# A change to a kernel

A Trainium2 kernel in raw Bass. Each change is traced through the code before it is run; then its result is given, and at the end why.

## The inputs

From the reference program:

~~~python
D_MODEL = 1024
BATCH = 1
SEQ = 128
DEPTH = 2
DEC_BATCH = 1
DEC_SEQ = 128
PAST_LEN = 128
GRID_W = 64
HEAD_DIM = 64
A_HEADS = 6
A_KV_HEADS = 2
A_GROUP = A_HEADS // A_KV_HEADS
WINDOW = 128
B_HEADS = 4
B_DK = 64
B_DV = 64
CHUNK = 64
F_BIAS = 3.0
C_HEADS = 6
C_Q_RANK = 256
C_KV_RANK = 128
C_NOPE = 64
C_ROPE = 32
C_QK = C_NOPE + C_ROPE
C_V = 64
A_Q = A_HEADS * HEAD_DIM
A_KV = A_KV_HEADS * HEAD_DIM
B_QK = B_HEADS * B_DK
B_V = B_HEADS * B_DV
C_OUT = C_HEADS * C_V
D_MIX = A_Q + B_V + C_OUT
IN_SIZES = (A_Q, A_KV, A_KV, B_QK, B_QK, B_V, B_V, 4 * B_HEADS, C_Q_RANK, C_KV_RANK, C_ROPE)
IN_SPLITS = tuple(sum(IN_SIZES[:i + 1]) for i in range(len(IN_SIZES) - 1))
D_IN = sum(IN_SIZES)
D_FF = 2816
N_EXPERTS = 8
TOP_K = 2
D_FF_EXPERT = 3584
N_DENSE = (DEPTH + 1) // 2
N_MOE = DEPTH // 2
Q_BLOCK = 128
ROPE_THETA = 10000.0
EPS = 1e-6
NEG_INF = -1e30
kernel_name = 'hybrid_diffusion_swa_mlstm_mla_step'
~~~

The reference program's inputs, by name, type and shape:

~~~text
x_prompt: float32 [1, 128, 1024]
x_sample: float32 [1, 128, 1024]
c: float32 [1, 1024]
cache_swa_k: float32 [1, 2, 128, 2, 64]
cache_swa_v: float32 [1, 2, 128, 2, 64]
cache_mla_ckv: float32 [1, 2, 128, 128]
cache_mla_krope: float32 [1, 2, 128, 32]
state_mlstm_C: float32 [1, 2, 2, 4, 64, 64]
state_mlstm_n: float32 [1, 2, 2, 4, 64]
state_mlstm_m: float32 [1, 2, 2, 4]
c_ctx: float32 [1024]
ada_w: float32 [2, 1024, 6144]
ada_b: float32 [2, 6144]
norm1_g: float32 [2, 1024]
norm2_g: float32 [2, 1024]
w_in: float32 [2, 1024, 2096]
a_qn_g: float32 [2, 64]
a_kn_g: float32 [2, 64]
a_sink: float32 [2, 6]
b_gate_b: float32 [2, 16]
b_hn_g: float32 [2, 64]
c_qa_g: float32 [2, 256]
c_kva_g: float32 [2, 128]
c_wuq: float32 [2, 256, 576]
c_wukv: float32 [2, 128, 768]
c_qn_g: float32 [2, 96]
c_kn_g: float32 [2, 96]
w_out: float32 [2, 1024, 1024]
ffn_w1: float32 [1, 1024, 2816]
ffn_w3: float32 [1, 1024, 2816]
ffn_w2: float32 [1, 2816, 1024]
moe_router: float32 [1, 1024, 8]
moe_w1: float32 [1, 8, 1024, 3584]
moe_w3: float32 [1, 8, 1024, 3584]
moe_w2: float32 [1, 8, 3584, 1024]
~~~

## The kernel

This version passes the check below. Parts that the changes do not touch are left out, as marked.

~~~python
import concourse.bass as bass
from concourse import mybir
from contextlib import ExitStack
import numpy as np
D = 1024
TOK = 128
DEPTH = 2
KD = D // 128
HD = 64
A_H, A_KV, A_G = 6, 2, 3
B_H = 4
C_H, C_NOPE, C_ROPE, C_V = 6, 64, 32, 64
C_QK = C_NOPE + C_ROPE
# ... lines 14 to 17 left out
EPS = 1e-6
GRID_W, THETA, BIG = 64, 10000.0, 1e30
IN_CUTS = [0, 420, 840, 1260, 1680, D_IN]
FF = 256
N_FF = D_FF // FF
FE = 1024
N_FE = -(-D_FFE // FE)
WIDE = [min(FE, D_FFE - FE * f) for f in range(N_FE)]
PIECES = [w // 256 for w in WIDE]
SLOT, N_SLOT = 2048, 7
PER_EXPERT = 3 * sum(PIECES)
# ... lines 29 to 40 stand in the diff
_at = 0
for _n, _w in (("ident", 128), ("s_le_t", 128), ("s_ge_t", 128), ("s_lt_t", 128), ("iota", 128),
               ("mask", 256), ("cosA", 32), ("sinA", 32), ("cosC", 16), ("sinC", 16), ("iota8", 8)):
    CONST[_n] = (_at, _at + _w)
    _at += _w
# ... lines 46 to 48 left out
for _n, _w in (("a_qn_g", 64), ("a_kn_g", 64), ("c_qa_g", 256), ("c_kva_g", 128), ("c_qn_g", 96), ("c_kn_g", 96),
               ("b_hn_g", 64), ("b_gate_b", 16), ("a_sink", 6), ("m0", 8)):
# ... lines 51 to 73 left out
def build_program(nc, I, O):
    f32, i32, u32, f32r = mybir.dt.float32, mybir.dt.int32, mybir.dt.uint32, mybir.dt.float32r
    ALU, ACT, AX = mybir.AluOpType, mybir.ActivationFunctionType, mybir.AxisListType
    ctx = ExitStack()
    with ctx:
# ... lines 79 to 96 left out
        gcol = sb("gcol", [C_QK, DEPTH, 4])
# ... lines 98 to 110 left out
        bias = sb("bias", [128, 2, 512])
# ... lines 112 to 118 left out
        PS = ctx.enter_context(nc.psum_tensor("PS", [128, 8, 512], f32))
        def K(name, rows=128):
            return cst[0:rows, CONST[name][0]:CONST[name][1]]
        def G(l, name):
            return gain[:, l, GAIN[name][0]:GAIN[name][1]]
        def R(s, a, n, parts=128):
            return scr[0:parts, s, a:a + n]
        def SM(s, a, n, parts=128):
            return small[0:parts, s, a:a + n]
        def bank(b, n=512, parts=128, a=0):
            return PS[0:parts, b, a:a + n]
        def banks(b, n, parts=128):
            return PS[0:parts, :, :].rearrange("p b n -> p (b n)")[:, b * 512:b * 512 + n]
# ... lines 132 to 135 left out
        SQ, QK, QKT, VC = 0, 1728, 3456, 5760
# ... lines 137 to 154 left out
        def sig_(s):
            return xr[:, s, 520:776]
        def h8_(s):
# ... lines 158 to 165 stand in the diff
            a = SLOT * (N_HI + i % n_lo)
            return parts[:, a:a + SLOT]
        a_hi = parts[:, 0:SLOT].rearrange("p (k t) -> p k t", k=KD)
# ... lines 169 to 193 left out
        def c_(s, name, n=None):
            a, w = cols[name]
            return SM(s, a, n or w)
# ... lines 197 to 199 left out
        def add(words, src, **dims):
            n = len(loads)
            dst = slot(n, words).rearrange("p (a c) -> p a c", **dims)
            loads.append((dst, [(dst, src)]))
            return n
        def add_up(f, half):
            n = len(loads)
            dst = slot(n).rearrange("p (a c) -> p a c", a=4)
# ... lines 208 to 213 left out
        EARLY = 1
# ... lines 215 to 219 left out
        def in_load(l, s, n, half):
            c0, c1 = IN_CUTS[n:n + 2]
# ... lines 222 to 229 left out
        def first_ada_load(i):
            n = len(loads)
            dst = slot(n).rearrange("p (k t c) -> p k t c", k=2, t=2)
# ... lines 233 to 246 left out
        g_ada, early_of, g_after_1 = EARLY, [], []
# ... lines 248 to 306 left out
                return (2, 3, 0, 4, 7)[n]
            return (6 if s else 0) + n % 2 if l else 2 + 4 * s + n % 2
        def ada_banks(g):
# ... lines 310 to 316 stand in the diff
            if f:
                expert_order += [("w2", f - 1, i) for i in range(PIECES[f - 1])]
        expert_order += [("w2", N_FE - 1, i) for i in range(PIECES[N_FE - 1])]
# ... lines 320 to 324 left out
        slot_used = sem("slot_used")
# ... lines 326 to 331 left out
        state_out = [sem("state_out0"), sem("state_out1")]
# ... lines 333 to 351 left out
        Q = {n: sem(n) for n in names}
# ... lines 353 to 356 left out
        def _(sp):
            for n, (_, pieces) in enumerate(loads):
# ... lines 359 to 363 left out
                for dst, src in pieces:
                    sp.dma_start(dst, src).then_inc(slot_full[n % N_SLOT], 16)
            def expert_loads(e, it):
                for j, (kind, f, i) in enumerate(expert_order):
                    n = W0 + j
                    if kind == "w2":
                        r0 = FE * f + 256 * i
# ... lines 371 to 375 left out
                    dst = slot(n).rearrange("p (a c) -> p a c", a=src.shape[1])
# ... lines 377 to 379 left out
                    sp.dma_start(dst, src).then_inc(slot_full[n % N_SLOT], 16)
# ... lines 381 to 389 left out
            for l in range(DEPTH):
                sp.wait_ge(out_sem[l], 16 * 4)
                sp.wait_ge(state_out[l], 16 * 3)
# ... lines 393 to 395 left out
        def _(pool):
            for l in range(DEPTH):
                if l == 0:
                    pool.wait_ge(slot_full[first["ada", 0, 6] % N_SLOT], full_at[first["ada", 0, 6]])
                else:
                    pool.wait_ge(Q["h_ready"], 5)
                def load(dst, src, **how):
                    pool.dma_start(dst, src, **how).then_inc(small_in[l], 16)
# ... lines 404 to 413 left out
                for par in range(2):
                    for d in range(2):
                        dst = C0n0[64 * par:64 * par + 64, l, d, :, :]
# ... lines 417 to 424 left out
            for l in range(DEPTH):
                u = 2 * l
                def store(dst, src, s=out_sem[l], **how):
                    pool.dma_start(dst, src, **how).then_inc(s, 16)
                pool.wait_ge(Q["h_ready"], 10 * l + 5)
# ... lines 430 to 443 left out
                for j in range(2):
# ... lines 445 to 449 left out
                    for s in range(2):
                        pool.dma_start(gate[:, s, j, :], MOD[l, j, s:s + 1, D * j:D * j + D].broadcast_to([128, D])).then_inc(gate_in, 16)
# ... lines 452 to 481 left out
        def _(pe):
            mm, tr = nc.tensor.matmul, nc.tensor.transpose
            def wait(name, v):
                pe.wait_ge(Q[name], v)
# ... lines 486 to 496 left out
            def T(out, src):
                k = src.shape[0]
                return tr(out, src, ident[0:k, 0:k])
            pe.wait_ge(first_in, 16 * N_FIRST)
            T(bank(0, 2 * KD), crow[:, :])
            T(bank(1, 4 * KD), ngrow[:, :]).then_inc(setup_T, 1)
# ... lines 503 to 511 left out
            def columns_of(g):
                wait("modrow_ready", g + 1)
                if g:
                    wait("turned_out", g)
                for c in range(4):
                    last = T(bank(ada_banks(g)[1], 128, a=128 * c), modrow[:, g % 2, 128 * c:128 * c + 128])
                last.then_inc(Q["turned"], 1)
# ... lines 519 to 525 stand in the diff
                    columns_of(g)
                    g += 1
                    yield
# ... lines 529 to 578 left out
            def in_proj(l, s):
                norm_done(l, 0, s)
                for n in range(5):
                    c = IN_CUTS[n + 1] - IN_CUTS[n]
                    if n >= 2:
                        wait("h_ready", 10 * l + 5 * s + n - 1)
                    for half in range(2):
                        w = weights(first["in", l, s, n, half])
                        for k in range(4):
                            last = mm(bank(in_bank(l, s, n), c), xnT[:, s, 4 * half + k, :], w[:, k, :],
                                      start=(half == 0 and k == 0), stop=(half == 1 and k == 3))
                        last.then_inc(slot_used, 1)
# ... lines 591 to 597 stand in the diff
                        last = mm(bank(b0 + hi // 3 * 2 + a // 512, 128, a=a % 512), qT(hi), kT(hi, kt),
                                  start=True, stop=True)
# ... lines 600 to 613 stand in the diff
                        last = mm(bank(b0 + 3, HD, a=HD * hi), pT[:, 128 * i:128 * i + 128], v(hi, kt),
                                  start=(kt == 0), stop=(kt == n_kt - 1))
                last.then_inc(Q["O" + X], 1)
                yield
# ... lines 618 to 624 stand in the diff
                b0 = 4 * s
                for r in range(3):
                    T(bank(b0, 128, a=128 * r), qk[:, 128 * r:128 * r + 128])
                if s == 0:
                    last = T(bank(b0, 128, a=384), ka_out[:, :])
                else:
                    T(bank(b0, 128, a=384), qk[:, 384:512])
                    last = T(bank(b0 + 1, 128), ctx_k[:, l, :])
# ... lines 633 to 647 left out
            def group_B(l, s):
                u = 2 * l + s
                b0 = 4 * s
# ... lines 651 to 681 left out
                if s == 0:
# ... lines 683 to 686 left out
                    mm(out[:, :, 4:8], to_all(ident[:, 0:1]), m16[:, :, 4:8], start=True, stop=True).then_inc(Q["last_mm"], 1)
# ... lines 688 to 694 left out
                if s == 1:
                    for c in range(8):
                        hh, d = c % 4, c // 4
                        p0 = 64 * (hh % 2)
                        last = mm(bank(b0 + 3 * (hh % 2), 65, a=65 * (2 * d + hh // 2)), head(0, hh),
                                  C0n0[p0:p0 + 64, l, d, hh // 2, :], start=True, stop=True)
                else:
                    wait("kw_ready", l + 1)
                    kw = R(0, KW, 512)
                    for c in range(8):
                        last = mm(bank(b0 if c >= 4 else b0 + 3, 65, parts=64, a=65 * (c % 4)),
                                  kw[:, 64 * c:64 * c + 64], v1[:, c % 4, :], start=True, stop=True)
                last.then_inc(Q["num_mm"], 1)
# ... lines 708 to 718 stand in the diff
                if s == 0:
                    last = T(bank(b0 + 3, 128, a=256), ckv_out[:, :])
                else:
                    T(bank(b0 + 3, 128, a=256), c_lat[:, 512:640])
                    last = T(bank(b0 + 3, 128, a=384), ctx_ckv[:, l, :])
# ... lines 724 to 730 stand in the diff
                        last = mm(bank(b0 + n, 288), t[:, 128 * k:128 * k + 128], uq[:, k, 288 * n:288 * n + 288],
                                  start=(k == 0), stop=(k == 1))
                last.then_inc(slot_used, 1)
                for n in range(2):
                    last = mm(bank(b0 + 2 + n, 384), t[:, 256:384], ukv[:, 0, 384 * n:384 * n + 384], start=True, stop=True)
                last.then_inc(slot_used if s == 0 else Q["C_mm"], 1)
                yield
                if s == 1:
                    wait("C_heads", u + 1)
                    for n in range(2):
                        last = mm(bank(b0 + 2 + n, 384), t[:, 384:512], ukv[:, 0, 384 * n:384 * n + 384],
                                  start=True, stop=True)
                    last.then_inc(slot_used, 1)
# ... lines 744 to 750 stand in the diff
                yield
                wait("TC1_a", u + 1)
                wait("TC1_d", u + 1)
                if s == 1:
                    for i in range(16, nh):
# ... lines 756 to 773 stand in the diff
                wait("oT_d", 2 * l + s + 1)
                if s == 1:
                    wait("turned_out", early_of[l])
                t = oT(s)
                for i in range(4):
                    n, half = i // 2, i % 2
# ... lines 780 to 786 stand in the diff
            def mixer(l, ada):
                pieces = {"i1": in_proj(l, 1), "a": ada, "o0": out_proj(l, 0),
                          "A0": group_A(l, 0), "B0": group_B(l, 0), "C0": group_C(l, 0),
                          "A1": group_A(l, 1), "B1": group_B(l, 1), "C1": group_C(l, 1)}
                for token in PLAN[l]:
                    if token in pieces:
                        next(pieces[token])
            def dense_ffn():
                def up(f, half, s):
                    hi, lo = split_weights(first["up", f, half])
# ... lines 797 to 812 left out
                def down(f, streams=(0, 1)):
                    hi, lo = split_weights(first["w2", f])
# ... lines 815 to 854 left out
            def routing():
# ... lines 856 to 861 left out
                mm(bank(3, 8, a=16), ones, sel[1], start=False, stop=True).then_inc(Q["pos_mm"], 1)
            def experts():
# ... lines 864 to 883 left out
                def expert(it, final):
# ... lines 885 to 890 left out
                    def up(kind, f):
# ... lines 892 to 895 left out
                        for i in range(PIECES[f]):
                            if f == 0 and kind == "w1" and i in (0, PIECES[0] // 2):
                                wait_it("xe_ready", 2, 1 + (i > 0))
                            hi, lo = expert_weights((kind, f, i), per)
# ... lines 900 to 913 left out
                    def down(f, pieces):
# ... lines 915 to 919 left out
                        for i in pieces:
                            hi, lo = expert_weights(("w2", f, i), 2)
# ... lines 922 to 993 left out
        def _(act):
            A = nc.scalar.activation
            chain = [0]
            def wait(name, v):
                act.wait_ge(Q[name], v)
            def link(ins):
                chain[0] += 1
                ins.then_inc(act_chain, 1)
                act.wait_ge(act_chain, chain[0])
            for dst, src, s in ((crow[0:KD, :], I["c_ctx"].rearrange("(k p) -> k p", p=128), first_in),
# ... lines 1004 to 1008 left out
                act.dma_start(dst, src).then_inc(s, 16)
# ... lines 1010 to 1027 left out
            def split_hi(n):
                act.wait_ge(slot_full[n % N_SLOT], full_at[n])
                act.wait_ge(slot_used, hi_after[n] + 1)
                A(hi_part[n], slot(n), ACT.Copy).then_inc(hi_ready, 1)
# ... lines 1032 to 1045 left out
            def norm(l, j, s):
# ... lines 1047 to 1051 left out
                A(xr[:, s, :], x[:, s, :], ACT.Square, accum_out=c_(s, "ssq")).then_inc(Q["ssq_ready"], 1)
            def norm_out(l, j, s):
# ... lines 1054 to 1059 left out
                for k in range(4):
                    last = A(xnT[:, s, k, :], bank(4 * s, 128, a=128 * k), ACT.Identity,
                             scale=modS[:, j, k, s:s + 1], bias=modT[:, 2 * j, k, s:s + 1])
                last.then_inc(Q["xnT_a"], 1)
                if nu in (2, 3):
# ... lines 1065 to 1067 left out
                    act.wait_ge(state_out[0], 16 * 3)
                    A(a_hi[:, 0:4, 128 * s:128 * s + 128], xnT[:, s, 0:4, :], ACT.Copy).then_inc(Q["xs_hi"], 1)
            def in_proj(l, s):
                for n in range(5):
                    yield
                    summed(act, first["in", l, s, n, 1])
                    c0, c1 = IN_CUTS[n:n + 2]
                    A(h[:, s, c0:c1], bank(in_bank(l, s, n), c1 - c0), ACT.Copy).then_inc(Q["h_ready"], 1)
# ... lines 1076 to 1095 stand in the diff
                u = 2 * l + s
                wait("TA", u + 1)
                n = 512 + 128 * s
                A(R(s, QKT, n), banks(4 * s, n), ACT.Copy).then_inc(Q["TA_ready"], 1)
                yield
                yield from softmax(l, s, "A", HD ** -0.5, 1 + s)
            def gates_B(l, s):
# ... lines 1103 to 1105 left out
                A(expl, expl, ACT.Ln, bias=1.0).then_inc(Q["log_ready"], 1)
            def group_B(l, s):
                u = 2 * l + s
                wait("bc_T", u + 1)
                A(R(s, QKT, 512), bank(4 * s + 1), ACT.Copy).then_inc(Q["qkB_T"], 1)
# ... lines 1111 to 1117 left out
                A(sig_(s), h[:, s, BO:BO + 256], ACT.Exp, scale=-1.0).then_inc(Q["E_ready"], 1)
                yield
                if s == 0:
                    wait("ws_arg", l + 1)
                    A(c_(0, "ws"), c_(0, "ws"), ACT.Exp).then_inc(Q["ws_ready"], 1)
                yield
                if s == 0:
                    wait("num_mm", u + 1)
                    st = R(0, ST, 520, 64)
                    A(st[:, 0:260], bank(3, 260, 64), ACT.Copy)
                    A(st[:, 260:520], bank(0, 260, 64), ACT.Copy).then_inc(Q["state_copied"], 1)
# ... lines 1129 to 1151 stand in the diff
                    return A(dst, src[:, :, :, C_NOPE:128], ACT.Copy)
# ... lines 1153 to 1177 stand in the diff
            def mixer(l, ada):
                pieces = {"i1": in_proj(l, 1), "a": ada, "o0": out_proj(l, 0),
                          "A0": group_A(l, 0), "B0": group_B(l, 0), "C0": group_C(l, 0),
                          "A1": group_A(l, 1), "B1": group_B(l, 1), "C1": group_C(l, 1)}
                for token in PLAN[l]:
                    if token in pieces:
                        next(pieces[token])
                    elif token == "g1":
# ... lines 1186 to 1189 left out
            def dense_ffn():
                act.wait_ge(zeros_ready, 4)
                for f in range(N_FF):
                    for b in range(3 * f, min(3 * f + 3, 2 * N_EXP + 1)):
                        act.dma_start(XY[b].rearrange("p (a c) -> p a c", a=8),
                                      zeros[:, :].unsqueeze(1).broadcast_to([128, 8, 128])).then_inc(zero_put, 16)
# ... lines 1196 to 1212 left out
            def routing():
                wait("gap_ready", 1)
                a = cols["e2"][0]
                A(small[:, :, a:a + 1], small[:, :, a:a + 1], ACT.Exp).then_inc(Q["gap_exp"], 1)
                rows_back(1)
            def rows_back(s):
                wait("xn_T", s + 1)
                A(xr[:, s, 0:512], bank(4 * s), ACT.Copy).then_inc(Q["xn_a"], 1)
            def expert_hi(it, j, first=False):
# ... lines 1222 to 1225 left out
                A(w_hi(j), slot(n), ACT.Copy).then_inc(hi_ready, 1)
# ... lines 1227 to 1231 left out
            def experts():
# ... lines 1233 to 1236 left out
                def expert(it, final):
                    def wait_it(name, per, v):
                        act.wait_ge(Q[name], it * per + v)
                    def turned(f):
# ... lines 1241 to 1243 left out
                        A(t_hi[:, 0:WIDE[f]], banks(6, WIDE[f]), ACT.Copy).then_inc(Q["e_hT_hi"], 1)
                    def silu(f):
# ... lines 1246 to 1248 left out
                        A(hid_e[:, 0:WIDE[f]], banks(0, WIDE[f]), ACT.Silu).then_inc(Q["e_silu"], 1)
                    for j, (kind, f, i) in list(enumerate(expert_order))[AHEAD:]:
# ... lines 1251 to 1253 left out
                        if j == AHEAD + 2:
                            act.wait_ge(slot_used, it * PER_EXPERT + W0)
                            act.wait_ge(y_put, it * 16 + 16)
                            A(y_e[:, 0:512], bank(4), ACT.Copy).then_inc(Q["y_a"], 1)
                        if final and j == AHEAD + 8:
                            act.wait_ge(y_put, last * 16 + 32)
                            A(n_done, ident[:, 0:1], ACT.Copy).then_inc(Q["y_all"], 1)
# ... lines 1261 to 1277 left out
                A(hotT, bank(2, 256), ACT.Copy).then_inc(Q["hotT_ready"], 1)
# ... lines 1279 to 1321 left out
        def _(dve):
            v = nc.vector
            TT, TS, STT, RED = v.tensor_tensor, v.tensor_scalar, v.scalar_tensor_tensor, v.tensor_reduce
            chain = [0]
            def wait(name, n):
                dve.wait_ge(Q[name], n)
            def link(ins):
                chain[0] += 1
                ins.then_inc(dve_chain, 1)
                dve.wait_ge(dve_chain, chain[0])
            def rsqrt(s, n):
                def col(name):
                    a = cols[name][0]
                    return small[:, :, a:a + n] if s is None else c_(s, name, n)
                y, t, w, half = col("rs"), col("tmp"), col("var"), col("bits")
                if n == 1:
                    TS(half, w, -0.5, None, ALU.mult)
                link(TS(y.bitcast(i32), w.bitcast(i32), -0.5, float(0x5F3759DF), ALU.mult, ALU.add))
                for _ in range(3):
                    if n == 1:
                        link(TS(t, y, y, half, ALU.mult, ALU.mult))
                        link(TS(y, t, 1.5, y, ALU.add, ALU.mult))
                    else:
                        link(TT(t, y, y, ALU.mult))
                        link(STT(t, t, -0.5, w, ALU.mult, ALU.mult))
                        link(STT(y, t, 1.5, y, ALU.add, ALU.mult))
                return y
# ... lines 1349 to 1352 left out
            v.memset(bias[:, :, :], 0.0).then_inc(zeros_ready, 1)
# ... lines 1354 to 1358 left out
            def split_lo(n):
# ... lines 1360 to 1362 left out
                TT(lo_part[n], slot(n), hi_part[n].bitcast(f32), ALU.subtract).then_inc(split_done, 1)
            def rows_out(g):
# ... lines 1365 to 1370 left out
                TT(modrow[:, g % 2, :], bank(ada_banks(g)[0]), bias[:, g % 2, :], ALU.add).then_inc(Q["modrow_ready"], 1)
            def first_out(half):
# ... lines 1373 to 1375 left out
                TT(modrow[:, 0, r], bank(6, 256), bias[:, 0, r], ALU.add).then_inc(Q["modrow_ready" if half else "rows_h"], 1)
# ... lines 1377 to 1388 left out
            def columns_out(g):
# ... lines 1390 to 1396 left out
                if i != 1:
# ... lines 1398 to 1400 left out
                    STT(modS[:, j, :, :], modT[:, 2 * j + 1, :, :], 1.0, gains_l, ALU.add, ALU.mult).then_inc(Q["mod_ready"], 1)
# ... lines 1402 to 1416 left out
            def norm(l, j, s):
# ... lines 1418 to 1421 left out
                TS(xr[:, s, :], x[:, s, :], r, None, ALU.mult).then_inc(Q["xr_ready"], 1)
            def norm_out(l, j, s):
# ... lines 1424 to 1430 left out
                if nu in (2, 3):
# ... lines 1432 to 1436 left out
                    TT(a_lo[:, :, t], xnT[:, s, :, :], a_hi[:, :, t].bitcast(f32), ALU.subtract).then_inc(Q["xs_ready"], 1)
            def rope(x_, out, cos, sin, n, half, tmp):
                x1, x2 = x_[:, :, 0:half], x_[:, :, half:2 * half]
                c = cos.unsqueeze(1).broadcast_to([128, n, half])
                s_ = sin.unsqueeze(1).broadcast_to([128, n, half])
                TT(tmp[0], x1, c, ALU.mult)
                TT(tmp[1], x2, s_, ALU.mult)
                TT(tmp[2], x1, s_, ALU.mult)
                link(TT(tmp[3], x2, c, ALU.mult))
                TT(out[:, :, 0:half], tmp[0], tmp[1], ALU.subtract)
                return TT(out[:, :, half:2 * half], tmp[2], tmp[3], ALU.add)
# ... lines 1448 to 1477 stand in the diff
                a8 = h[:, s, 0:512]
                link(TT(R(s, SQ, 512), a8, a8, ALU.mult))
                link(RED(c_(s, "tmp", 8), R(s, SQ, 512).rearrange("p (h d) -> p h d", h=8), AX.X, ALU.add))
                link(TS(c_(s, "var", 8), c_(s, "tmp", 8), 1.0 / HD, EPS, ALU.mult, ALU.add))
                r = rsqrt(s, 8)
                link(TT(R(s, SQ, 512).rearrange("p (h d) -> p h d", h=8), a8.rearrange("p (h d) -> p h d", h=8),
                        r.unsqueeze(2).broadcast_to([128, 8, HD]), ALU.mult))
                qg = G(l, "a_qn_g").unsqueeze(1).broadcast_to([128, 3, HD])
                kg = G(l, "a_kn_g").unsqueeze(1).broadcast_to([128, 2, HD])
# ... lines 1487 to 1507 left out
            def gates_B(l, s):
                wait("h_ready", 10 * l + 5 * s + 4)
                link(TT(c_(s, "g16"), h[:, s, BG:BG + 16], G(l, "b_gate_b"), ALU.add))
                STT(two(s, "absf"), gates_of(s, 1), -1.0, gates_of(s, 1), ALU.mult, ALU.max).then_inc(Q["absf_ready"], 1)
# ... lines 1512 to 1515 left out
            def log_gates_B(l, s):
                wait("log_ready", 2 * l + s + 1)
                STT(two(s, "lf"), gates_of(s, 1), 0.0, two(s, "expl"), ALU.min, ALU.subtract).then_inc(Q["lf_ready"], 1)
            def group_B(l, s):
# ... lines 1520 to 1523 left out
                TT(two(s, "u"), gates_of(s, 0), bank(4 * s, 8).rearrange("p (d h) -> p d h", d=2), ALU.subtract).then_inc(Q["u_ready"], 1)
# ... lines 1525 to 1544 left out
                if s == 0:
                    wait("last_mm", l + 1)
                    TT(c_(0, "ws"), c_(0, "u"), bank(0, 8, a=288), ALU.subtract).then_inc(Q["ws_arg"], 1)
# ... lines 1548 to 1580 left out
                last.then_inc(Q["num_read"], 1)
                wait("num_read", u + 1)
# ... lines 1583 to 1609 left out
            def norms_C(l, s):
                u = 2 * l + s
                wait("h_ready", 10 * l + 5 * s + 5)
# ... lines 1613 to 1617 left out
                link(TS(c_(s, "var")[:, 1:2], c_(s, "tmp")[:, 1:2], 1.0 / C_KVR, EPS, ALU.mult, ALU.add))
                r = rsqrt(s, 2)
                STT(cq_(s), lat[:, 0:256], r[:, 0:1], G(l, "c_qa_g"), ALU.mult, ALU.mult)
                STT(ckv_out[:, :] if s == 0 else c_lat[:, 512:640], lat[:, 256:384], r[:, 1:2], G(l, "c_kva_g"),
                    ALU.mult, ALU.mult).then_inc(Q["cn_ready"], 1)
            def group_C(l, s):
                u = 2 * l + s
                yield
# ... lines 1626 to 1636 stand in the diff
                    TT(tail[:, 0:6, :], tail[:, 0:6, :], G(l, "c_qn_g")[:, C_NOPE:].unsqueeze(1).broadcast_to([128, 6, C_ROPE]), ALU.mult)
# ... lines 1638 to 1652 stand in the diff
            def residual(l, j, s, n, src, tmp):
                xs = x[:, s, 512 * n:512 * n + 512]
                link(TT(tmp, src, gate[:, s, j, 512 * n:512 * n + 512], ALU.mult))
                last = TT(xs, xs, tmp, ALU.add)
                if n == 1:
                    last.then_inc(Q["x_done"], 1)
                    wait("x_done", 4 * l + 2 * j + s + 1)
                else:
# ... lines 1661 to 1667 stand in the diff
            def residuals(l, s):
                for n in range(2):
# ... lines 1670 to 1676 stand in the diff
                          "A0": group_A(l, 0), "B0": group_B(l, 0), "C0": group_C(l, 0),
                          "A1": group_A(l, 1), "B1": group_B(l, 1), "C1": group_C(l, 1)}
                for token in PLAN[l]:
                    if token in pieces:
                        next(pieces[token])
                    elif token == "n1":
                        norms_A(l, 1)
                    elif token == "g1":
# ... lines 1685 to 1717 left out
            def routing():
# ... lines 1719 to 1731 left out
                TT(two("e2", 1), v8[:, :, 1:2], v8[:, :, 0:1], ALU.subtract).then_inc(Q["gap_ready"], 1)
# ... lines 1733 to 1735 left out
                i1, i2 = two("if", 1), two("if", 2)[:, :, 1:2]
# ... lines 1737 to 1759 left out
            def expert_lo(it, j, first=False):
# ... lines 1761 to 1763 left out
                TT(w_lo(j, 3), slot(W0 + j), w_hi(j).bitcast(f32), ALU.subtract).then_inc(split_done, 1)
            def expert_x(it):
                for half in range(2):
                    dve.wait_ge(Q["xe_hi"], it * 2 + (half + 1))
                    k = slice(4 * half, 4 * half + 4)
                    TT(xe_lo[:, k, :].rearrange("p k t -> p (k t)"), bank(2 + half),
                       xe_hi[:, k, :].rearrange("p k t -> p (k t)").bitcast(f32), ALU.subtract).then_inc(Q["xe_ready"], 1)
            def experts():
# ... lines 1772 to 1784 left out
                v.memset(banks(4, 1024), 0.0).then_inc(Q["zeroed"], 1)
# ... lines 1786 to 1814 left out
                def expert(it, final):
# ... lines 1816 to 1821 left out
                    def gated(f):
                        wait_it("e_silu", N_FE, f + 1)
                        summed(dve, W0 + expert_at["w3", f, PIECES[f] - 1], it)
                        TT(hid_e[:, 0:WIDE[f]], hid_e[:, 0:WIDE[f]], banks(2, WIDE[f]), ALU.mult).then_inc(Q["e_hid"], 1)
# ... lines 1826 to 1875 left out
            for l in range(DEPTH):
# ... lines 1877 to 1891 left out
                dve.wait_ge(state_out[l], 16 * 3)
# ... lines 1893 to 1933 left out
~~~

## The check

Each version is built for the chip and then run in the instruction-level simulator with its race detector on. The run must end, and the outputs must be finite and agree with the reference within bounds. A version can fail by a data race, a semaphore race, a deadlock, NaN or inf, wrong values, a read of memory that it has not written, or a refusal by the build. The simulator fills memory that was never written with NaN and refuses most reads of bytes that still belong to an earlier tile.

## Change 1, to the kernel above

~~~diff
--- before.py
+++ after.py
@@ -29,12 +29,12 @@
 PHASE_1 = {0: """
 A0 i1 A0 i1 A0 i1 A0 B0 i1 B0 i1 n1 B0 i1 i1 B0 B0 t0 i1 C0 t0 i1 C0 t0 i1 C0 a a a a a C0 g1 a C0 a a C0 a C0
 """, 1: """
-A0 i1 A0 i1 A0 i1 A0 B0 i1 B0 i1 n1 B0 i1 B0 B0 t0 i1 C0 t0 t0 i1 C0 i1 C0 i1 A1 A1 C0 g1 C0 l1 c1 A1 C0 A1 C0
+A0 i1 A0 i1 A0 i1 A0 B0 i1 n1 B0 i1 B0 A1 i1 B0 A1 B0 t0 i1 A1 C0 t0 t0 i1 g1 C0 i1 l1 A1 C0 i1 c1 B1 C0 B1 C0 B1 C0 C0
 """}
 PHASE_2 = {0: """
-A1 l1 a A1 a c1 a a A1 a A1 B1 a B1 a B1 a o0 o0 B1 B1 a C1 t1 a C1 t1 t1 a C1 o0 a o0 a a C1 a C1 a a o0 C1 r0 r0 a C1
+A1 l1 c1 C1 A1 C1 A1 C1 B1 A1 C1 B1 B1 C1 B1 C1 B1 t1 a t1 a t1 C1 a o0 o0 a a o0 a a o0 a o0 a r0 r0 a a a a a a a a a
 """, 1: """
-a B1 a B1 a B1 o0 o0 B1 B1 a C1 t1 C1 t1 t1 a C1 o0 a o0 C1 a C1 a o0 C1 r0 r0 a C1
+B1 C1 B1 C1 C1 t1 a t1 a t1 C1 a o0 o0 C1 a a C1 o0 a o0 a a C1 o0 r0 r0 a
 """}
 PLAN = [(PHASE_1[l] + PHASE_2[l]).split() for l in range(2)]
 CONST = {}
@@ -158,8 +158,12 @@
             return xn_flat[:, 1024 * s:1024 * s + 768]
         def cq_(s):
             return c_lat[:, 256 * s:256 * s + 256]
+        def lane(X, s):
+            return 0 if X == "C" else s
         def oT(s):
-            return R(s, 4096 if s else QKT, 1024)
+            return R(1, 4096 if s else QK, 1024)
+        def o_banks(s):
+            return (6, 7) if s else (4, 5)
         def w_hi(i):
             return parts[:, SLOT * (i % N_HI):SLOT * (i % N_HI) + SLOT]
         def w_lo(i, n_lo):
@@ -310,7 +314,7 @@
             if g == early_of[0]:
                 return 2, 3
             l = 0 if g < early_of[0] else 1
-            return (4, 5) if g < g_after_1[l] else (2, 3)
+            return (4, 5) if g < g_after_1[l] else (6, 7)
         expert_order = []
         for f in range(N_FE):
             expert_order += [(kind, f, i) for kind in ("w1", "w3") for i in range(PIECES[f])]
@@ -519,7 +523,7 @@
             def chunks(g):
                 while True:
                     if g == g_after_1[g >= early_of[0]]:
-                        wait("oC", 2 * (g >= early_of[0]) + 1)
+                        wait("num_read", 2 * (g >= early_of[0]) + 2)
                     for k in range(KD):
                         rows_of(g, k)
                         yield
@@ -591,7 +595,8 @@
                         yield
             def scores_softmax_out(l, s, X, qT, kT, v, n_kt):
                 u = 2 * l + s
-                b0 = 4 * s
+                sc = lane(X, s)
+                b0 = 4 * sc
                 for hi in range(6):
                     for kt in range(n_kt):
                         a = (hi % 3 * n_kt + kt) * 128
@@ -600,14 +605,14 @@
                 last.then_inc(Q["S" + X], 1)
                 yield
                 wait("P" + X, u + 1)
-                p = R(s, SQ, 6 * n_kt * 128)
+                p = R(sc, SQ, 6 * n_kt * 128)
                 for i in range(6 * n_kt):
                     last = T(bank(b0 + i // 4, 128, a=128 * (i % 4)), p[:, 128 * i:128 * i + 128])
                 last.then_inc(Q["PT" + X], 1)
                 yield
                 wait("PT" + X + "_a", u + 1)
                 wait("PT" + X + "_d", u + 1)
-                pT = R(s, QK, 6 * n_kt * 128)
+                pT = R(sc, QK, 6 * n_kt * 128)
                 for hi in range(6):
                     for kt in range(n_kt):
                         i = hi * n_kt + kt
@@ -618,7 +623,7 @@
             def group_A(l, s):
                 u = 2 * l + s
                 wait("qkA_ready", u + 1)
-                wait("h_ready", 10 * l + 5 * s + 5)
+                wait("h_ready", 10 * l + 5 * s + 2)
                 if s == 1:
                     wait("turned_out", g_after_1[l])
                 qk = R(s, QK + 512 * s, 512)
@@ -708,11 +713,13 @@
                 yield
             def group_C(l, s):
                 u = 2 * l + s
-                b0 = 4 * s
+                b0 = 0
                 wait("cn_ready", u + 1)
-                wait("num_read", u + 1)
                 if s == 0:
+                    wait("num_read", u + 1)
                     wait("state_copied", l + 1)
+                else:
+                    wait("oC", u)
                 cn = cq_(s)
                 T(bank(b0 + 3, 128), cn[:, 0:128])
                 T(bank(b0 + 3, 128, a=128), cn[:, 128:256])
@@ -724,7 +731,7 @@
                 last.then_inc(Q["TC"], 1)
                 yield
                 wait("TC_ready", u + 1)
-                t = R(s, QKT, 512)
+                t = R(0, QKT, 512)
                 uq, ukv = weights(first["uq", l, s]), weights(first["ukv", l, s])
                 for n in range(2):
                     for k in range(2):
@@ -744,7 +751,7 @@
                 yield
                 wait("qkC_ready", u + 1)
                 nh = 12 + 6 * s
-                qk = R(s, QK, nh * 96).rearrange("p (h d) -> p h d", h=nh)
+                qk = R(0, QK, nh * 96).rearrange("p (h d) -> p h d", h=nh)
                 for i in range(min(nh, 16)):
                     last = T(bank(b0 + i // 4, 128, 96, 128 * (i % 4)), qk[:, i, :])
                 last.then_inc(Q["TC1"], 1)
@@ -756,18 +763,21 @@
                         last = T(bank(b0, 128, 96, 128 * (i % 4)), qk[:, i, :])
                     last.then_inc(Q["TC2"], 1)
                     wait("TC2_a", l + 1)
-                qkT = R(s, QKT, nh * 128, 96)
+                qkT = R(0, QKT, nh * 128, 96)
                 def qT(hi):
                     return qkT[:, 128 * hi:128 * hi + 128]
                 def kT(hi, kt):
                     return qkT[:, 128 * (6 + 6 * kt + hi):128 * (7 + 6 * kt + hi)]
                 def v(hi, kt):
-                    return R(s, VC + 384 * kt + 64 * hi, 64)
+                    return R(0, VC + 384 * kt + 64 * hi, 64)
                 yield from scores_softmax_out(l, s, "C", qT, kT, v, 1 + s)
             def out_proj(l, s):
                 wait("oC", 2 * l + s + 1)
+                if s == 0:
+                    wait("num_read", 2 * l + 2)
+                b0 = 0 if s else 4
                 for k in range(KD):
-                    last = T(bank(4 * s + k // 4, 128, a=128 * (k % 4)), o[:, s, 128 * k:128 * k + 128])
+                    last = T(bank(b0 + k // 4, 128, a=128 * (k % 4)), o[:, s, 128 * k:128 * k + 128])
                 last.then_inc(Q["o_T"], 1)
                 yield
                 wait("oT_a", 2 * l + s + 1)
@@ -780,7 +790,7 @@
                     w = weights(first["out", l, s, i])
                     for k in range(4):
                         a = 128 * (4 * half + k)
-                        last = mm(bank(6 * s + n), t[:, a:a + 128], w[:, k, :],
+                        last = mm(bank(o_banks(s)[n]), t[:, a:a + 128], w[:, k, :],
                                   start=(half == 0 and k == 0), stop=(half == 1 and k == 3))
                     last.then_inc(slot_used, 1)
                     yield
@@ -1076,20 +1086,21 @@
                     yield
             def softmax(l, s, X, scale, n_kt):
                 u = 2 * l + s
+                sc = lane(X, s)
                 wait("nm" + X, u + 1)
-                p = R(s, SQ, 6 * n_kt * 128)
+                p = R(sc, SQ, 6 * n_kt * 128)
                 w = 128 * n_kt
                 for hi in range(6):
-                    last = A(p[:, w * hi:w * hi + w], banks(4 * s + hi // 3 * 2, 3 * w)[:, w * (hi % 3):w * (hi % 3) + w], ACT.Exp,
-                             bias=c_(s, "nm")[:, hi:hi + 1],
-                             scale=scale if X == "A" else c_(s, "sq")[:, hi:hi + 1], accum_out=c_(s, "ls")[:, hi:hi + 1])
+                    last = A(p[:, w * hi:w * hi + w], banks(4 * sc + hi // 3 * 2, 3 * w)[:, w * (hi % 3):w * (hi % 3) + w], ACT.Exp,
+                             bias=c_(sc, "nm")[:, hi:hi + 1],
+                             scale=scale if X == "A" else c_(sc, "sq")[:, hi:hi + 1], accum_out=c_(sc, "ls")[:, hi:hi + 1])
                 if X == "A":
                     last = A(c_(s, "es"), c_(s, "es"), ACT.Exp)
                 last.then_inc(Q["P" + X], 1)
                 yield
                 wait("PT" + X, u + 1)
                 n = 512 * n_kt
-                A(R(s, QK, n), banks(4 * s, n), ACT.Copy).then_inc(Q["PT" + X + "_a"], 1)
+                A(R(sc, QK, n), banks(4 * sc, n), ACT.Copy).then_inc(Q["PT" + X + "_a"], 1)
                 yield
                 yield
             def group_A(l, s):
@@ -1129,23 +1140,23 @@
                 yield
             def group_C(l, s):
                 u = 2 * l + s
-                b0 = 4 * s
+                b0 = 0
                 wait("TC", u + 1)
-                A(R(s, QKT, 384 + 128 * s), bank(b0 + 3, 384 + 128 * s), ACT.Copy).then_inc(Q["TC_ready"], 1)
+                A(R(0, QKT, 384 + 128 * s), bank(b0 + 3, 384 + 128 * s), ACT.Copy).then_inc(Q["TC_ready"], 1)
                 yield
                 if s == 0:
                     summed(act, first["ukv", l, 0])
                 else:
                     wait("C_mm", l + 1)
-                heads = R(s, QK, 18 * 96).rearrange("p (h d) -> p h d", h=18)
+                heads = R(0, QK, 18 * 96).rearrange("p (h d) -> p h d", h=18)
                 def halves(b, n):
                     return PS[:, b:b + 2, 0:n]
-                A(R(s, QK, 576).rearrange("p (a n) -> p a n", a=2), halves(b0, 288), ACT.Copy)
+                A(R(0, QK, 576).rearrange("p (a n) -> p a n", a=2), halves(b0, 288), ACT.Copy)
                 def kv(set_):
                     src = halves(b0 + 2, 384).rearrange("p a (h d) -> p a h d", h=3)
                     dst = heads[:, 6 + 6 * set_:12 + 6 * set_, 0:C_NOPE].rearrange("p (a h) d -> p a h d", a=2)
                     A(dst, src[:, :, :, 0:C_NOPE], ACT.Copy)
-                    dst = R(s, VC + 384 * set_, 384).rearrange("p (a h d) -> p a h d", a=2, h=3)
+                    dst = R(0, VC + 384 * set_, 384).rearrange("p (a h d) -> p a h d", a=2, h=3)
                     kr = h[:, s, CKR:CKR + C_ROPE] if set_ == 0 else ctx_kr[:, l, :]
                     A(heads[:, 6 + 6 * set_:12 + 6 * set_, C_NOPE:C_QK],
                       kr.unsqueeze(1).broadcast_to([128, 6, C_ROPE]), ACT.Copy)
@@ -1153,25 +1164,26 @@
                 kv(0).then_inc(Q["C_heads"], 1)
                 yield
                 if s == 1:
+                    act.wait_ge(state_out[l], 16 * 3)
                     summed(act, first["ukv", l, 1])
                     kv(1).then_inc(Q["C_headsx"], 1)
                     wait("C_headsx", l + 1)
                 wait("C_heads", u + 1)
                 nh = 12 + 6 * s
-                A(R(s, SQ, nh * 96), R(s, QK, nh * 96), ACT.Square).then_inc(Q["C_sq"], 1)
+                A(R(0, SQ, nh * 96), R(0, QK, nh * 96), ACT.Square).then_inc(Q["C_sq"], 1)
                 yield
                 wait("TC1", u + 1)
-                A(R(s, QKT, 768, 96), banks(b0, 768, 96), ACT.Copy, scale=gcol[:, l, 2 * s:2 * s + 1])
-                A(R(s, QKT + 768, 256, 96), banks(b0, 1024, 96)[:, 768:1024], ACT.Copy, scale=gcol[:, l, 2 * s + 1:2 * s + 2])\
+                A(R(0, QKT, 768, 96), banks(b0, 768, 96), ACT.Copy, scale=gcol[:, l, 2 * s:2 * s + 1])
+                A(R(0, QKT + 768, 256, 96), banks(b0, 1024, 96)[:, 768:1024], ACT.Copy, scale=gcol[:, l, 2 * s + 1:2 * s + 2])\
                     .then_inc(Q["TC1_a"], 1)
                 yield
                 if s == 1:
                     wait("TC2", l + 1)
-                    A(R(s, QKT + 2048, 256, 96), bank(b0, 256, 96), ACT.Copy, scale=gcol[:, l, 1:2]).then_inc(Q["TC2_a"], 1)
+                    A(R(0, QKT + 2048, 256, 96), bank(b0, 256, 96), ACT.Copy, scale=gcol[:, l, 1:2]).then_inc(Q["TC2_a"], 1)
                 yield from softmax(l, s, "C", C_QK ** -0.5, 1 + s)
             def out_proj(l, s):
                 wait("o_T", 2 * l + s + 1)
-                A(oT(s)[:, 0:512], bank(4 * s), ACT.Copy).then_inc(Q["oT_a"], 1)
+                A(oT(s)[:, 0:512], bank(0 if s else 4), ACT.Copy).then_inc(Q["oT_a"], 1)
                 yield
                 for _ in range(4):
                     yield
@@ -1448,30 +1460,31 @@
             def softmax(l, s, X, scale, n_kt):
                 u = 2 * l + s
                 w = 128 * n_kt
+                sc = lane(X, s)
                 wait("S" + X, u + 1)
-                lots = banks(4 * s, 2048).rearrange("p (a n) -> p a n", a=2)[:, :, 0:3 * w]
-                link(RED(c_(s, "mx").rearrange("p (a h) -> p a h", a=2), lots.rearrange("p a (h n) -> p a h n", h=3),
+                lots = banks(4 * sc, 2048).rearrange("p (a n) -> p a n", a=2)[:, :, 0:3 * w]
+                link(RED(c_(sc, "mx").rearrange("p (a h) -> p a h", a=2), lots.rearrange("p a (h n) -> p a h n", h=3),
                          AX.X, ALU.max))
                 if X == "A":
-                    sink, mx = G(l, "a_sink"), c_(s, "mx")
+                    sink, mx = G(l, "a_sink"), c_(sc, "mx")
                     link(STT(mx, mx, scale, sink, ALU.mult, ALU.max))
-                    TT(c_(s, "es"), sink, mx, ALU.subtract)
-                    TS(c_(s, "nm"), c_(s, "mx"), -1.0, None, ALU.mult).then_inc(Q["nm" + X], 1)
+                    TT(c_(sc, "es"), sink, mx, ALU.subtract)
+                    TS(c_(sc, "nm"), c_(sc, "mx"), -1.0, None, ALU.mult).then_inc(Q["nm" + X], 1)
                 else:
-                    STT(c_(s, "nm"), c_(s, "mx"), -1.0, c_(s, "sq"), ALU.mult, ALU.mult).then_inc(Q["nm" + X], 1)
+                    STT(c_(sc, "nm"), c_(sc, "mx"), -1.0, c_(sc, "sq"), ALU.mult, ALU.mult).then_inc(Q["nm" + X], 1)
                 yield
                 wait("P" + X, u + 1)
                 if X == "A":
-                    link(TT(c_(s, "ls"), c_(s, "ls"), c_(s, "es"), ALU.add))
-                link(v.reciprocal(c_(s, "rinv"), c_(s, "ls")))
+                    link(TT(c_(sc, "ls"), c_(sc, "ls"), c_(sc, "es"), ALU.add))
+                link(v.reciprocal(c_(sc, "rinv"), c_(sc, "ls")))
                 wait("PT" + X, u + 1)
                 n, all_ = 512 * n_kt, 768 * n_kt
-                v.tensor_copy(R(s, QK + n, all_ - n), banks(4 * s, all_)[:, n:all_]).then_inc(Q["PT" + X + "_d"], 1)
+                v.tensor_copy(R(sc, QK + n, all_ - n), banks(4 * sc, all_)[:, n:all_]).then_inc(Q["PT" + X + "_d"], 1)
                 yield
                 wait("O" + X, u + 1)
                 a = 0 if X == "A" else 640
-                TT(o[:, s, a:a + 384].rearrange("p (h d) -> p h d", d=HD), bank(4 * s + 3, 384).rearrange("p (h d) -> p h d", d=HD),
-                   c_(s, "rinv").unsqueeze(2).broadcast_to([128, 6, HD]), ALU.mult).then_inc(Q["o" + X], 1)
+                TT(o[:, s, a:a + 384].rearrange("p (h d) -> p h d", d=HD), bank(4 * sc + 3, 384).rearrange("p (h d) -> p h d", d=HD),
+                   c_(sc, "rinv").unsqueeze(2).broadcast_to([128, 6, HD]), ALU.mult).then_inc(Q["o" + X], 1)
                 yield
             def norms_A(l, s):
                 wait("h_ready", 10 * l + 5 * s + 2)
@@ -1626,11 +1639,11 @@
                 yield
                 wait("C_sq", u + 1)
                 nh = 12 + 6 * s
-                qk = R(s, QK, nh * 96).rearrange("p (h d) -> p h d", h=nh)
-                sq = R(s, SQ, nh * 96).rearrange("p (h d) -> p h d", h=nh)
-                link(RED(c_(s, "tmp", nh), sq, AX.X, ALU.add))
-                link(TS(c_(s, "var", nh), c_(s, "tmp", nh), 1.0 / C_QK, EPS, ALU.mult, ALU.add))
-                r = rsqrt(s, nh)
+                qk = R(0, QK, nh * 96).rearrange("p (h d) -> p h d", h=nh)
+                sq = R(0, SQ, nh * 96).rearrange("p (h d) -> p h d", h=nh)
+                link(RED(c_(0, "tmp", nh), sq, AX.X, ALU.add))
+                link(TS(c_(0, "var", nh), c_(0, "tmp", nh), 1.0 / C_QK, EPS, ALU.mult, ALU.add))
+                r = rsqrt(0, nh)
                 last = TT(qk[:, 6:nh, :], qk[:, 6:nh, :], r[:, 6:nh].unsqueeze(2).broadcast_to([128, nh - 6, C_QK]), ALU.mult)
                 if s == 1:
                     tail = qk[:, 0:12, C_NOPE:C_QK]
@@ -1638,15 +1651,15 @@
                     link(last)
                     link(TT(tail[:, 6:12, :], tail[:, 6:12, :], G(l, "c_kn_g")[:, C_NOPE:].unsqueeze(1).broadcast_to([128, 6, C_ROPE]), ALU.mult))
                     last = rope(tail, tail, K("cosC"), K("sinC"), 12, 16,
-                                [R(s, SQ + 192 * i, 192).rearrange("p (h d) -> p h d", h=12) for i in range(4)])
+                                [R(0, SQ + 192 * i, 192).rearrange("p (h d) -> p h d", h=12) for i in range(4)])
                 last.then_inc(Q["qkC_ready"], 1)
-                TS(c_(s, "sq"), r[:, 0:6], C_QK ** -0.5, None, ALU.mult)
+                TS(c_(0, "sq"), r[:, 0:6], C_QK ** -0.5, None, ALU.mult)
                 yield
                 wait("TC1", u + 1)
                 n = 128 * min(nh, 16)
-                last = TS(R(s, QKT + 1024, 512, 96), banks(4 * s, n, 96)[:, 1024:1536], gcol[:, l, 2 * s + 1:2 * s + 2], None, ALU.mult)
+                last = TS(R(0, QKT + 1024, 512, 96), banks(0, n, 96)[:, 1024:1536], gcol[:, l, 2 * s + 1:2 * s + 2], None, ALU.mult)
                 if s == 1:
-                    last = TS(R(s, QKT + 1536, 512, 96), banks(4 * s, n, 96)[:, 1536:2048], gcol[:, l, 1:2], None, ALU.mult)
+                    last = TS(R(0, QKT + 1536, 512, 96), banks(0, n, 96)[:, 1536:2048], gcol[:, l, 1:2], None, ALU.mult)
                 last.then_inc(Q["TC1_d"], 1)
                 yield
                 yield from softmax(l, s, "C", C_QK ** -0.5, 1 + s)
@@ -1661,7 +1674,7 @@
                     link(last)
             def out_proj(l, s):
                 wait("o_T", 2 * l + s + 1)
-                v.tensor_copy(oT(s)[:, 512:1024], bank(4 * s + 1)).then_inc(Q["oT_d"], 1)
+                v.tensor_copy(oT(s)[:, 512:1024], bank(1 if s else 5)).then_inc(Q["oT_d"], 1)
                 yield
                 for _ in range(4):
                     yield
@@ -1670,7 +1683,7 @@
                     if n == 0:
                         dve.wait_ge(gate_in, 32 * gates_by(3 * l + 1))
                     summed(dve, first["out", l, s, 2 * n + 1])
-                    residual(l, 0, s, n, bank(6 * s + n), R(s, 5120 * s, 512))
+                    residual(l, 0, s, n, bank(o_banks(s)[n]), R(1, 5120 * s, 512))
                     yield
             def mixer(l, ada):
                 pieces = {"a": ada, "o0": out_proj(l, 0), "r0": residuals(l, 0), "t0": tail_B(l, 0), "t1": tail_B(l, 1),
~~~

### Trace

1. Hunks in order.
 - PLAN: layer 0 moves C1 beside A1 and B1. Layer 1 moves A1 and B1 into phase 1, among i1 and C0.
 - `lane`, `oT`, `o_banks`: C always uses lane 0. oT(0) moves to R(1, QK, 1024), and out_proj outputs move to banks 4,5 (s=0) or 6,7 (s=1).
 - `ada_banks`: late chunks use 6,7 instead of 2,3.
 - `chunks`: waits num_read instead of oC.
 - PE `scores_softmax_out`: banks and scratch follow `lane`.
 - PE `group_A`: h_ready threshold goes from +5 to +2.
 - PE `group_C`: b0 = 0; s=1 waits oC for stream 0 instead of num_read.
 - PE `out_proj`: s=0 waits num_read 2l+2 and transposes into 4,5; s=1 into 0,1.
 - ACT softmax, group_C, out_proj: the same lane move, plus a state_out wait before kv(1).
 - DVE softmax, group_C, out_proj, residuals: the same, with residual scratch in R(1, ...).

2. Do the token counts still match the generators? PE group_C yields 7 times, group_A 4, out_proj 5. New layer 0 phase 2 has C1 x7, A1 x4, B1 x5, o0 x5, a x18 (18 before). New layer 1 has i1 x10, A1 x4, C0 x7, C1 x7, B1 3+2, o0 x5, a x9 (9 before). No generator is exhausted and no piece is left short.

3. C in lane 0, stream 1 after stream 0. `wait("oC", u)` with u = 2l+1 needs stream 0 of the same layer finished, including DVE's read of bank 3. After oC, scratch lane 0 is free of stream 0's P, pT and v. In layer 0 the last C0 token precedes the first C1. In layer 1, phase 1 ends with `C0 C0` and phase 2 opens `B1 C1`. Each engine reaches C0's end first, so this wait adds no cycle.

4. oT(0) in R(1, QK, 1024) covers words 1728..2751 of lane 1, where group A and B of stream 1 work. `wait("num_read", 2 * l + 2)` comes before the o_T transposes into 4,5, and oT is written only after o_T, so it is behind stream 1's num_read. Whether tail_B(l,1) still reads that range is in left-out lines. The t1 tokens stand before o0 on DVE, but ACT's half is ordered only by what is unseen. That point stays open.

5. ada_banks 6,7: the first chunk of that group waits num_read 2l+2, so stream 1's B readings in 4..7 are over, and out_proj(l,0) sits in 4,5. Out_proj s=1 uses 6,7 only after `wait("turned_out", early_of[l])`. This closes on that line.

6. PE group_A's lowered threshold. The old `wait("h_ready", 10*l+5*s+5)` held A until all five in_proj pieces of its stream had been copied from PSUM. Does anything else need that? The qk operands need only h[0:512], so +2 covers the data: IN_CUTS gives 840 columns after two pieces, and norms_A itself waits +2. The banks are a separate question.

7. Banks of A1. b0 = 4, n_kt = 2. The scores go to `bank(b0 + hi // 3 * 2 + a // 512, ...)` with a = (hi%3*2+kt)*128.
 - hi=0: a=0,128, bank 4.
 - hi=2: a=512,640, bank 5.
 - hi=3: bank 6.
 - hi=5: a=512,640, bank 7.
 DVE reads them by `banks(4 * sc, 2048)` and ACT by `banks(4 * sc + hi // 3 * 2, 3 * w)`. So A1 needs 4, 5, 6 and 7.

8. Banks of i1 in layer 1. `return (6 if s else 0) + n % 2 if l else 2 + 4 * s + n % 2` gives 6,7,6,7,6 for l=1, s=1. The guard of the earlier `return (2, 3, 0, 4, 7)[n]` is left out. Could it cover l=1, s=1? Then n=0 would sit in bank 2 at i1 #1-#2, between A0 tokens whose scores write banks 0 and 2, and n=1 in bank 3, where A0's O lands; the passing plan interleaves just these. So the tuple does not serve this stream, and i1 uses 6,7.

9. Layer 1 phase 1 by hand: `A0 i1 A0 i1 A0 i1 A0 B0 i1 n1 B0 i1 B0 A1 i1 B0 A1 B0 t0 i1 A1 C0 t0 t0 i1 ...`.
 PE's i1 #2n+1 and #2n+2 are the two halves of piece n.
 - i1 #5: n=2 half 0, bank 6.
 - A1 #1: transposes into 4,5.
 - i1 #6: n=2 finished in bank 6.
 - A1 #2: scores into 4..7.
 - i1 #7: n=3 half 0, bank 7, `start=(half == 0 and k == 0)`.
 - A1 #3: waits PA, then PT.
 - i1 #8: n=3 finished.
 - A1 #4: O into bank 7.

10. Is i1 #7 held until the scores in bank 7 are read? Its printed waits are the weights and `wait("h_ready", 10 * l + 5 * s + n - 1)` = 10+5+2 = 17, which ACT met after piece n=1. norms_A already demanded that before A1 #1. Nothing there concerns nmA or PA. The PE's `wait("P" + X, u + 1)` stands in A1 #3, after i1 #7. `B0` #5 lies between; its waits are partly unseen, but they belong to stream 0's B. To protect bank 7 one of them would have to show, directly or through another engine, that A1's six Exp instructions are complete. The PE token `t0` is not a piece and issues nothing.

11. So the PE writes bank 7 while DVE's RED takes the max over banks 4..7 and while ACT's Exp for hi=5 reads the same bank and quadrants. The Trainium skill's PSUM page says TensorE writing and ScalarE or VectorE reading one bank x quadrant at once raises a collision, and that nothing in the hardware arbitrates. The engine queues run independently, and no semaphore orders this pair.

12. The reverse pair: A1 #2 starts scores in bank 6 while ACT may still be copying piece n=2 from it. ACT's order is A1 #1 (TA_ready), then the n=2 copy at its i1 #6. TA_ready therefore fires before that copy, and the value that shows the copy done, h_ready 18, is awaited first at n=4 (15+4-1 = 18), in i1 #9. The removed +5 was the ordering line. A1 #4's O into bank 7 against the n=3 copy is a third instance: PTA_a precedes that copy on ACT.

13. Layer 0 escapes: its i1 tokens all lie in phase 1 and A1 in phase 2, though there too only +2 is awaited. The last copy (piece 4, bank 6) is likely covered by `c1`, since norms_C waits h_ready +5, but that feeds C1, not A1. The A1 #2 scores may thus be loosely ordered there as well.

14. Weighing. No deadlock shows: producers of A1, C0 and C1 come earlier in the same PLAN on every engine. Operands stay legal, and no space grows. The bank 7 and bank 6 conflicts in layer 1 lack any printed wait. On a chip the `start` write could also spoil the scores and give wrong values, but in the check the detector should meet the unordered PSUM accesses first. The forecast is a data race in PSUM between in_proj(1,1) and group_A(1,1).

Verdict before the run: it fails with a data race (chance of passing: 10 in 100).

### Result

The version failed with a data race.

~~~text
PsumBankConflict: PSUM bank conflict (core 0): PE WRITE(PS) and the earlier Activation READ(PS) both use PSUM bank 0, partitions 0-31, and nothing orders them: the earlier instruction is Activation instruction #29 and engine PE is only synchronized with Activation instructions through #28.
Prior Instruction I-4782 : ACT Activation wait:S[slot_used]>=16 out=[dt.float32@arena_set+840:[[18016, 128], [1, 420]]] in=[dt.float32@PS_set:[[4096, 128], [1, 420]], 0, 1, 0] func=ActivationFunctionType.Copy  update:S[h_ready]++1
Current Instruction I-1110 :  PE Matmult wait:S[h_ready]>=2 out=[dt.float32@PS_set:[[4096, 128], [1, 128]]] in=[dt.float32@cst_set:[[1000, 128], [1, 128]], dt.float32@arena_set+5920:[[18016, 128], [1, 128]]] start_tensor_calc=True stop_tensor_calc=True is_transpose=True tile_size=(128, 128) tile_position=(0, 0) 
~~~

## Trying a fix

The ACT read is a 420-column copy to offset 840, `IN_CUTS[2]`: piece 2 of `in_proj(0, 0)`, which `(2, 3, 0, 4, 7)[n]` puts in bank 0. The PE write is a transpose of `group_A(0, 0)` into `bank(b0, ...)`, b0 = 0. Its `wait("h_ready", ...)` asks for 2; piece 2 makes the count 3. The change's +2 covers the operands but not the banks. Layer 1, stream 0 uses banks 0 and 1 up to piece 4, and every stream 1 uses 6 and 7, so +5 is needed again. With +5 alone, layer 1 would deadlock: its first `A1` follows five of the ten `i1` tokens, and PE would await pieces it has yet to issue. `A1` takes banks 4 to 7 and stream 0 takes 0 to 3, so its tokens must follow the last `i1`.

~~~diff
--- before.py
+++ after.py
@@ -30,5 +30,5 @@
 A0 i1 A0 i1 A0 i1 A0 B0 i1 B0 i1 n1 B0 i1 i1 B0 B0 t0 i1 C0 t0 i1 C0 t0 i1 C0 a a a a a C0 g1 a C0 a a C0 a C0
 """, 1: """
-A0 i1 A0 i1 A0 i1 A0 B0 i1 n1 B0 i1 B0 A1 i1 B0 A1 B0 t0 i1 A1 C0 t0 t0 i1 g1 C0 i1 l1 A1 C0 i1 c1 B1 C0 B1 C0 B1 C0 C0
+A0 i1 A0 i1 A0 i1 A0 B0 i1 n1 B0 i1 B0 i1 B0 B0 t0 i1 C0 t0 t0 i1 g1 C0 i1 C0 i1 A1 l1 A1 C0 A1 C0 A1 c1 B1 C0 B1 C0 B1
 """}
 PHASE_2 = {0: """
@@ -624,5 +624,5 @@
                 u = 2 * l + s
                 wait("qkA_ready", u + 1)
-                wait("h_ready", 10 * l + 5 * s + 2)
+                wait("h_ready", 10 * l + 5 * s + 5)
                 if s == 1:
                     wait("turned_out", g_after_1[l])
~~~

With +5 every copy out of the projection banks precedes group A's first transpose, and in layer 1 all ten `i1` tokens precede `A1`, so the wait can be met. The counts stay i1 10, A1 4, B0 5, C0 7, B1 3, and weight users keep their order. What remains open is the rest of the change: `oT(0)` in lane 1 beside `tail_B`, and banks 0 and 1 for the last `out_proj`, where left-out lines decide. Chance of passing: 62 in 100.

The patched version failed with a data race.

~~~text
PsumBankConflict: PSUM bank conflict (core 0): Activation READ(PS) and the earlier PE WRITE(PS) both use PSUM bank 4, partitions 0-31, and nothing orders them: the earlier instruction is PE instruction #345 and engine Activation is only synchronized with PE instructions through #341. Two engines may not access one 2048-byte PSUM bank within the same 32-partition quadrant at the same time, reads included and whether or not their bytes overlap (here partitions 0-127 on PE and 0-127 on Activation): the bank is one single-ported RAM per partition and the hardware does not arbitrate. On trn2 the NEFF runs to completion and NRT reports TRAINIUM_NC_ERROR_TYPE_PSUM_COLLISION (NRT_EXEC_COMPLETED_WITH_ERR, code 1004), a colliding read can return corrupted data and a colliding Activation or DVE write is mostly dropped; measured for every pairing of a PE write, an Activation read or write and a DVE read or write in one block, clean across quadrants and across banks. Order the two with a semaphore wait, or put them on different banks. (neuron-cc's scheduler fences such pairs, in a pass concourse 
~~~

### A second try, on top of the first

The first fault is gone; another that it hid now shows. The message, cut before its instruction list, has ACT read bank 4 while synchronized with PE through #341, and PE #345 writes that bank. Layer 0's new phase 2 runs `C1 B1 A1 C1`: five A1 and B1 tokens in, `B1` #1 stands before `A1` #4. At `A1` #3 PE transposes p into banks 4 to 6, and ACT copies `banks(4 * sc, n)`, n = 1024, after waiting only `PTA`, likely #341. PE waits `PTA_a` in `A1` #4, so `B1` #1 goes ahead of it; its left-out lines likely write bank 4. The repair can put `A1` #4 before `B1` #1, as the passing plan did. Swapping the two tokens does so. Layer 1 already keeps that order.

~~~diff
--- before.py
+++ after.py
@@ -33,5 +33,5 @@
 """}
 PHASE_2 = {0: """
-A1 l1 c1 C1 A1 C1 A1 C1 B1 A1 C1 B1 B1 C1 B1 C1 B1 t1 a t1 a t1 C1 a o0 o0 a a o0 a a o0 a o0 a r0 r0 a a a a a a a a a
+A1 l1 c1 C1 A1 C1 A1 C1 A1 B1 C1 B1 B1 C1 B1 C1 B1 t1 a t1 a t1 C1 a o0 o0 a a o0 a a o0 a o0 a r0 r0 a a a a a a a a a
 """, 1: """
 B1 C1 B1 C1 C1 t1 a t1 a t1 C1 a o0 o0 C1 a a C1 o0 a o0 a a C1 o0 r0 r0 a
~~~

PE now meets `wait("PTA_a", 2)` and `wait("PTA_d", 2)` before any work of `B1`, so banks 4 to 6 are read out first. The swap keeps every token count, and neither group loads weights, so the load order stands. The remaining risk lies later: `oT(0)` in lane 1 beside `tail_B`, and banks 0 and 1 shared by the last `out_proj` and the next norm, where left-out lines decide. Chance of passing: 64 in 100.

The patched version passed the check.

The runs confirm that +5 ended the bank 0 conflict and the swap the bank 4 conflict; on a chip the patched version was not run. The patch cures both and keeps C in lane 0. It gives up layer 1's overlap of `A1` with `i1` and `B0`. No run tested the layer 1 move alone. That the ACT read was `A1` #3's copy, and that `B1` #1 wrote as PE #345, was inferred: the message is cut, and the lines of `group_B` that would show the write are left out. In "five A1 and B1 tokens in", `B1` #1 is the fourth.

## Why change 1 failed

The deciding rule, given by the messages and by the Trainium skill's PSUM page: two engines on one bank and quadrant must be ordered, whether or not their bytes overlap. The hardware does not arbitrate, and colliding readers mostly get wrong data, so on a chip the results would be at risk whenever two such accesses overlap in time. A wait for operands frees a bank only where it also covers the other engine's last access there. `qkA_ready` adds no later order as far as printed, since norms_A also waits +2. Before the change, +5 put all five copies ahead of A.

The second rule is that a wait orders what its own queue issues after it, and what another queue issues after waiting in turn for that; it does nothing for what its own queue issued before it. PE's wait for `PTA_a` stands in the group's fourth token, so another group's token placed ahead of it on the same banks goes unguarded. Before the change, all four `A1` tokens preceded the first `B1` in both layers.

The trace in hindsight. The forecast of a data race was right, but by other pairs than those reported. Step 12 named the deciding line, "The removed +5 was the ordering line". Step 6 left the banks to later steps, which tried only stream 1.

Step 13 is false: "Layer 0 escapes". A0 of layer 0 waits for 2 while piece 2 still sits in bank 0. The same step's doubt about layer 0's A1 #2 is also unfounded: in `A1 l1 c1 C1 A1` the PE's first C1 comes before A1 #2 and waits `cn_ready`, which norms_C gives only after `h_ready` 10, so the piece 4 copy precedes those scores by queue order. Step 14's final pair, "between in_proj(1,1) and group_A(1,1)", is false for the first report, which is stream 0 of layer 0.

Step 1 is false where it says that layer 1 moves A1 into phase 1: its four A1 tokens already stood there, after the tenth i1, and the change only put them earlier, while three B1 tokens are new to that phase. Its "move" of out_proj's outputs for s=1 is no move either, since `bank(6 * s + n)` already gave 6 and 7.

The second fault went unseen: step 2 counted layer 0's A1 and B1 tokens and no step followed their order, where B1 #1 stands before A1 #4.

The layer 1 pairs in banks 6 and 7 were not reported, since no run got that far with them in place; the patched version removes them, with A1 after the tenth i1 and +5. Step 8 leans on a left-out guard. Step 4's tail_B doubt cannot be closed from the printed lines, but the patched version passed with `oT(0)` in lane 1.

To carry over. When a semaphore threshold is lowered because the data needs less, or tokens of a plan are reordered, list for every layer and stream which PSUM banks and quadrants another engine still reads or writes, and check that a wait, direct or through a third engine, orders those accesses before the next one there.
